# A change to a kernel

A Trainium2 kernel in Tile for eight cores. Each change is traced through the code before it is run; then its result is given, and at the end why.

## The inputs

From the reference program:

~~~python
D_MODEL = 2048
BATCH = 1
SEQ = 256
DEPTH = 1
GLA_HEADS = 4
GLA_DK = 128
GLA_DV = 256
GLA_RANK = 16
GLA_GATE_TEMP = 16.0
GLA_CHUNK = 64
GLA_K = GLA_HEADS * GLA_DK
GLA_V = GLA_HEADS * GLA_DV
MOBA_HEADS = 8
MOBA_HD = 128
MOBA_W = MOBA_HEADS * MOBA_HD
MOBA_BLOCK = 256
MOBA_TOPK = 3
MOBA_QCHUNK = 32
IN_SIZES = (GLA_K, GLA_K, GLA_V, GLA_V, GLA_RANK, MOBA_W, MOBA_W, MOBA_W, D_MODEL, D_MODEL)
IN_WIDTH = sum(IN_SIZES)
FFN_DIM = 5632
CONV_WIDTH = 3
N_MOD = 6
EPS = 1e-6
kernel_name = "hybrid_gla_moba_convffn_block"
_drawn_inputs = setup_float32
def setup_float32(seed: int = 0) -> dict:
    key = jax.random.key(0)
    ks = jax.random.split(key, 20)
    D, L = D_MODEL, DEPTH
    def w(k, shape, fan_in, s=1.0):
        return jax.random.normal(k, shape, jnp.float32) * (s * fan_in ** -0.5)
    def gain(k, shape):
        return 1.0 + 0.05 * jax.random.normal(k, shape, jnp.float32)
    return {
        "x": jax.random.normal(ks[0], (BATCH, SEQ, D), jnp.float32),
        "c": jax.random.normal(ks[1], (BATCH, D), jnp.float32),
        "w_ada": w(ks[2], (L, D, N_MOD * D), D, 0.5),
        "b_ada": 0.02 * jax.random.normal(ks[3], (L, N_MOD * D), jnp.float32),
        "g_pre_mix": gain(ks[4], (L, D)),
        "w_in": w(ks[5], (L, D, IN_WIDTH), D),
        "w_alpha_up": w(ks[6], (L, GLA_RANK, GLA_K), GLA_RANK),
        "b_alpha": 0.1 * jax.random.normal(ks[7], (L, GLA_K), jnp.float32),
        "g_gla_head": gain(ks[8], (L, GLA_DV)),
        "w_gla_out": w(ks[9], (L, GLA_V, D), GLA_V),
        "w_moba_out": w(ks[10], (L, MOBA_W, D), MOBA_W),
        "w_o": w(ks[11], (L, D, D), D),
        "g_post_mix": gain(ks[12], (L, D)),
        "g_pre_ffn": gain(ks[13], (L, D)),
        "w_up": w(ks[14], (L, D, 2 * FFN_DIM), D),
        "w_conv": w(ks[15], (L, CONV_WIDTH, 2 * FFN_DIM), CONV_WIDTH),
        "b_conv": 0.02 * jax.random.normal(ks[16], (L, 2 * FFN_DIM), jnp.float32),
        "w_down": w(ks[17], (L, FFN_DIM, D), FFN_DIM),
        "g_post_ffn": gain(ks[18], (L, D)),
    }
def setup_float32(seed=0):
    import zlib
    import numpy as np
    out = dict(_drawn_inputs(seed))
    spreads = {}
    factors = {'b_alpha': 4.361,
     'g_gla_head': 4.412,
     'g_post_mix': 3.842,
     'g_pre_ffn': 2.85,
     'b_conv': 7.648,
     'g_post_ffn': 4.078}
    for name, (base, spread) in spreads.items():
        noise = np.random.default_rng([zlib.crc32(name.encode()), seed]).standard_normal(out[name].shape)
        drawn = base * np.exp(spread * noise) if base else spread * noise
        out[name] = __import__('jax').numpy.asarray(drawn.astype(out[name].dtype))
    for name, factor in factors.items():
        out[name] = (out[name] * factor).astype(out[name].dtype)
    return out
def setup_inputs():
    return {k: jnp.asarray(v).astype(jnp.bfloat16) for k, v in setup_float32(0).items()}
~~~

## The kernel

This version passes the check below.

~~~python
from concourse import bass, mybir
from concourse.masks import make_identity
from concourse.replica_groups import get_cc_xor_peer_info
ALL = ("core_a", "core_b", "hbm")
QUAD = ("core_a", "core_b")
G8 = [list(range(8))]
F32 = mybir.dt.float32
BF = mybir.dt.bfloat16
ACT = mybir.ActivationFunctionType
OP = mybir.AluOpType
AX = mybir.AxisListType
ET = mybir.EngineType
D = 2048
T = 256
KT = 16
TOK = 32
HT = 16
TH = 128
EPS = 1e-6
FC = 704
BL = 32
NB = T // BL
CLAMP = 2.0**57
DEPTH = 4
def input_shard_spec():
    return {
        "b_alpha": (None, QUAD),
        "w_alpha_up": (None, None, QUAD),
        "w_gla_out": (None, None, ALL),
        "w_moba_out": (None, None, ALL),
        "w_o": (None, None, ALL),
        "w_down": (None, None, ALL),
    }
def kernel(tc, ins, outs):
    nc = tc.nc
    V, S, P, TE, SY = nc.vector, nc.scalar, nc.gpsimd, nc.tensor, nc.sync
    order_dep = mybir.DependencyInfo(mybir.DependencyClass.NoSync, mybir.DependencyReason.DATA)
    sync_dep = mybir.DependencyInfo(mybir.DependencyClass.Sync, mybir.DependencyReason.DATA)
    with tc.sbuf_pool(name="wt", bufs=1) as wp, tc.sbuf_pool(name="sb", bufs=1) as sp, tc.psum_pool(
        name="ps", bufs=8
    ) as pp, tc.manual_schedule(engines={ET.PE, ET.Activation, ET.DVE, ET.SP}):
        def bank(dt=F32):
            b = pp.tile([128, 512], F32, name="bank", tag="bank", bufs=6)
            return b if dt == F32 else b[:].bitcast(dt)
        def rows16(v):
            return v[:, :].rearrange("o (k p) -> (o k) p", p=128)
        S.preload_act_table_set("natural_log_exp_and_others")
        wo = wp.tile([128, KT, 256], BF, name="wo")
        SY.dma_start(out=wo[:, 0:6], in_=ins["w_o"][0, 0:768, :].rearrange("(k p) c -> p k c", p=128))
        pid = nc.snap(nc.partition_id())
        x_own = sp.tile([128, 2, 256], BF, name="x_own", tag="x_own")
        vec = sp.tile([44, 128], BF, name="vec")
        S.dma_start(out=vec[0:16, :], in_=rows16(ins["c"]))
        S.dma_start(out=vec[16:32, :], in_=rows16(ins["g_pre_mix"]))
        badar = ins["b_ada"][0, :].rearrange("(m r t p) -> m r t p", m=6, r=8, p=128)
        for t in range(2):
            S.dma_start(
                out=vec[32 + 6 * t : 38 + 6 * t, :],
                in_=badar[:, bass.ds(pid, 1), t, :].rearrange("m r p -> m (r p)"),
            )
        wga = sp.tile([128, 2, 16], BF, name="wga")
        S.dma_start(
            out=wga[:],
            in_=ins["w_in"][0, bass.ds(pid * 256, 256), 3072:3088].rearrange("(t p) c -> p t c", p=128),
        )
        h = SY.snap(pid // 2)
        par = nc.snap(pid % 2)
        stream, held, depth = [], [], [DEPTH]
        def load(dst, src):
            i = SY.dma_start(out=dst, in_=src)
            stream.append(i)
            if len(stream) > depth[0]:
                tc.add_manual_dep(i.ins, stream[-1 - depth[0]].ins.name, sync_dep, reason="bounded weight stream")
            while held:
                tc.add_manual_dep(i.ins, held.pop().ins.name, sync_dep, reason="an exchange goes first")
        def load_k(dst, src, piece=4):
            k = dst.shape[1]
            src = src.rearrange("(k p) c -> p k c", p=128)
            for a in range(0, k, piece):
                b = min(k, a + piece)
                load(dst[:, a:b, :], src[:, a:b, :])
        w_ada, w_in, w_up = ins["w_ada"], ins["w_in"], ins["w_up"]
        def ada_block(m, k0=0, t=None, k1=KT):
            t = t or wp.tile([128, KT, 256], BF, name=f"ada{m}", tag="blk", bufs=3)
            load_k(t[:, k0:k1], w_ada[0, k0 * 128 : k1 * 128, bass.ds(pid * 256 + m * D, 256)])
            return t
        ada1 = wp.tile([128, KT, 256], BF, name="ada1", tag="blk", bufs=3)
        load_k(ada1[:, 0:4], w_ada[0, 0:512, bass.ds(pid * 256 + D, 256)])
        SY.dma_start(
            out=x_own[:],
            in_=ins["x"][0, :, :].rearrange("(a r t) (g n) -> r (t g) a n", a=2, t=HT, g=8)[
                bass.ds(pid, 1)
            ].rearrange("r q a n -> q (r a) n"),
        )
        wa = {1: ada_block(1, 4, ada1), 0: ada_block(0)}
        ident = sp.tile([128, 128], BF, name="ident")
        make_identity(nc, ident[:])
        identf = sp.tile([128, 128], F32, name="identf")
        P.tensor_copy(identf[:], ident[:])
        gsum = sp.tile([128, HT, 8], F32, name="gsum")
        P.memset(gsum[:], 1.0 / D)
        P.affine_select(out=gsum[:], in_=gsum[:], compare_op=OP.is_ge, fill=0.0, base=0, pattern=[[-8, HT], [0, 8]], channel_multiplier=1)
        P.affine_select(out=gsum[:], in_=gsum[:], compare_op=OP.is_ge, fill=0.0, base=7, pattern=[[8, HT], [0, 8]], channel_multiplier=-1)
        ones = sp.tile([128, 128], BF, name="ones")
        P.memset(ones[:], 1.0 / 256)
        mneg = sp.tile([128, 128], BF, name="mneg")
        P.memset(mneg[:], 0.0)
        P.affine_select(out=mneg[:], in_=mneg[:], compare_op=OP.is_ge, fill=-1e30, base=0, pattern=[[-1, 128]], channel_multiplier=1)
        mtri = sp.tile([128, 128], F32, name="mtri")
        P.memset(mtri[:], 1.0)
        P.affine_select(out=mtri[:], in_=mtri[:], compare_op=OP.is_ge, fill=0.0, base=0, pattern=[[1, 128]], channel_multiplier=-1)
        zeros = sp.tile([128, T], F32, name="zeros")
        P.memset(zeros[:], 0.0)
        eps = sp.tile([128, 1], F32, name="eps")
        P.memset(eps[:], EPS)
        wgp = sp.tile([128, KT, 32], BF, name="wgp")
        P.memset(wgp[:], 0.0)
        wau4 = sp.tile([128, 128], BF, name="wau4")
        P.memset(wau4[:], 0.0)
        wau = sp.tile([16, 128], BF, name="wau")
        P.dma_start(out=wau[:], in_=ins["w_alpha_up"][0, :, :])
        vec2 = sp.tile([9, 128], BF, name="vec2")
        for i, g in enumerate(("g_post_mix", "g_pre_ffn", "g_post_ffn")):
            P.dma_start(out=vec2[2 * i : 2 * i + 2, :], in_=rows16(ins[g])[bass.ds(pid * 2, 2)])
        P.dma_start(out=vec2[6:8, :], in_=rows16(ins["g_gla_head"]))
        P.dma_start(out=vec2[8:9, :], in_=ins["b_alpha"][:, :])
        cvr = sp.tile([4, 2 * FC], BF, name="cvr")
        for i in range(2):
            P.dma_start(
                out=cvr[0:3, i * FC : (i + 1) * FC], in_=ins["w_conv"][0, :, bass.ds(pid * FC + i * 8 * FC, FC)]
            )
            P.dma_start(
                out=cvr[3:4, i * FC : (i + 1) * FC], in_=ins["b_conv"][:, bass.ds(pid * FC + i * 8 * FC, FC)]
            )
        def warm(n):
            b = bank()
            for _ in range(n):
                TE.matmul(b[:, 0:128], ident[:], ident[:], start=True, stop=True)
        def rstd(sums):
            w = sums.shape[1]
            b = bank()
            TE.matmul(b[:, 0:w], gsum[:].rearrange("p t g -> p (t g)"), sums, start=True, stop=True)
            r = sp.tile([128, 4], F32, name="rstd", tag="rstd", bufs=4)
            S.activation(r[:, 0:w], b[:, 0:w], ACT.Ln, bias=eps[:])
            S.activation(r[:, 2 : 2 + w], r[:, 0:w], ACT.Exp, scale=-0.5)
            return r[:, 2 : 2 + w]
        junk = sp.tile([128, 512], BF, name="junk", tag="junk")
        xs = sp.tile([128, 2], F32, name="xs")
        for a in range(2):
            S.activation(junk[:, a * 256 : (a + 1) * 256], x_own[:, a, :], ACT.Square, accum_out=xs[:, a : a + 1])
        r0 = rstd(xs[:])
        xn = sp.tile([128, 512], BF, name="xn")
        for a in range(2):
            V.tensor_scalar(xn[:, a * 256 : (a + 1) * 256], x_own[:, a, :], r0[:, a : a + 1], None, OP.mult)
        vps = bank(BF)
        TE.transpose(vps[:, 0:44], vec[:, :], ident[0:44, 0:44])
        vt = sp.tile([128, 44], F32, name="vt")
        V.tensor_copy(vt[:], vps[:, 0:44])
        ct = vt[:, 0:16]
        xps = bank(BF)
        for j in range(4):
            TE.transpose(xps[:, j * 128 : (j + 1) * 128], xn[:, j * 128 : (j + 1) * 128], ident[:])
        mine0 = sp.tile([128, 512], BF, name="mine0", tag="mine0")
        xall = sp.tile([128, 8, 512], BF, name="xall", tag="xall")
        for a in range(2):
            for j in range(2):
                V.tensor_tensor(
                    mine0[:].rearrange("p (g j a t) -> p a j g t", g=8, j=2, a=2)[:, a, j],
                    xps[:, (2 * a + j) * 128 : (2 * a + j + 1) * 128].rearrange("p (t g) -> p g t", g=8),
                    vt[:, 16 + j : 32 : 2].unsqueeze(2).to_broadcast([128, 8, HT]),
                    OP.mult,
                )
        ce = sp.tile([128, 16], F32, name="ce")
        S.activation(ce[:], ct, ACT.Exp, scale=-1.0)
        V.tensor_scalar_add(ce[:], ce[:], 1.0)
        V.reciprocal(ce[:], ce[:])
        cs = sp.tile([128, 16], BF, name="cs")
        V.tensor_tensor(cs[:], ct, ce[:], OP.mult)
        last_trigger = {}
        def exchange(dst, src, name, behind=(), after=None, **kw):
            block = nc.cur_bb.bb
            start = len(block.instructions)
            with tc.collective(replica_groups=G8, shared_outs=[dst], sems=1, stream=name) as cc:
                (recv,) = cc.sems
                inc = cc.remote_dma_broadcast_einops(dst, src, remote_sem=recv, **kw)
                made = [i for i in block.instructions[start:] if i.engine == ET.Pool]
                last_trigger[name] = made[-1]
                if after is not None:
                    tc.add_manual_dep(made[-1], after.ins.name, sync_dep, reason="weights go first")
                for other, whole in behind:
                    for i in made if whole else made[-1:]:
                        tc.add_manual_dep(i, last_trigger[other].name, order_dep, reason="order of the exchanges")
                cc.wait_inc(recv, inc, acquire=[dst])
        def gather(dst, src, name, behind=(), after=None):
            exchange(dst, src, name, behind, after, repeat="R p f -> S p R f")
        def scatter(dst, src, name):
            exchange(dst, src, name, rearrange="R p S f -> S p R f")
        modp = sp.tile([128, 44], F32, name="modp")
        def mods_mm(ms):
            b = bank()
            for m in ms:
                for t in range(2):
                    for k in range(KT):
                        TE.matmul(
                            b[:, 2 * m + t : 2 * m + t + 1],
                            wa[m][:, k, t * 128 : (t + 1) * 128],
                            cs[:, k : k + 1],
                            start=(k == 0),
                            stop=(k == KT - 1),
                        )
            return b
        def mods_add(ms, b):
            for m in ms:
                o = 2 * m if m < 2 else 2 * m + 32
                i = V.tensor_tensor(modp[:, o : o + 2], b[:, 2 * m : 2 * m + 2], vt[:, 32 + m : 39 + m : 6], OP.add)
            return i
        first_load = P.tensor_copy(modp[:, 4:36].rearrange("p (t c) -> p t c", t=2), wga[:])
        mb = mods_mm((1, 0))
        warm(28)
        gather(xall[:], mine0[:], "x")
        ready = mods_add((1, 0), mb)
        mall = sp.tile([128, 8, 36], F32, name="mall")
        gather(mall[:], modp[:, 0:36], "m")
        wproj = wp.tile([128, KT, 768], BF, name="wproj", tag="big")
        q4, hs = SY.snap(pid // 4), SY.snap(h % 2)
        c0 = SY.snap(q4 * 256 + hs * 512 + par * (q4 * 256 + 3088 - hs * 256))
        c2 = SY.snap(h * 256 + 2048 + par * (4112 - 2048))
        c3 = SY.snap(h * 256 + 1024 + par * (5136 - 1024))
        held.append(first_load)
        load_k(wproj[:, 0:4, 0:256], w_in[0, 0:512, bass.ds(c0, 256)])
        held.append(ready)
        load_k(wproj[:, 4:, 0:256], w_in[0, 512:, bass.ds(c0, 256)])
        load_k(wproj[:, :, 256:512], w_in[0, :, bass.ds(c2, 256)])
        load_k(wproj[:, :, 512:768], w_in[0, :, bass.ds(c3, 256)])
        wg = []
        for i in range(2):
            t = wp.tile([128, KT, 256], BF, name=f"wg{i}", tag=f"wg{i}")
            load_k(t, w_in[0, :, bass.ds(pid * 256 + 6160 + i * D, 256)])
            wg.append(t)
        wy = wp.tile([128, 2, 8, 256], BF, name="wy", tag="wy")
        load_k(wy[:, 0], ins["w_gla_out"][0, :, :])
        load_k(wy[:, 1], ins["w_moba_out"][0, :, :])
        for j in range(4):
            P.tensor_copy(wau4[32 * j : 32 * j + 16, :], wau[:])
        sc1 = sp.tile([128, KT], F32, name="sc1")
        sh1 = sp.tile([128, KT], F32, name="sh1")
        V.tensor_scalar_add(sc1[:].rearrange("p (c t) -> p c t", t=2), mall[:, :, 2:4], 1.0)
        V.tensor_copy(sh1[:].rearrange("p (c t) -> p c t", t=2), mall[:, :, 0:2])
        hT = sp.tile([128, KT, T], BF, name="hT", tag="hT")
        for k in range(KT):
            src = xall[:, :, k * TOK : (k + 1) * TOK].rearrange("p c (a t) -> p c a t", a=2)
            dst = hT[:, k, :].rearrange("p (a c t) -> p c a t", a=2, c=8)
            if k % 4 in (0, 2) or k == 3:
                V.tensor_scalar(dst, src, sc1[:, k : k + 1], sh1[:, k : k + 1], OP.mult, OP.add)
            elif k % 4 == 1:
                S.activation(dst, src, ACT.Identity, bias=sh1[:, k : k + 1], scale=sc1[:, k : k + 1])
            else:
                P.tensor_scalar(dst, src, sc1[:, k : k + 1], sh1[:, k : k + 1], OP.mult, OP.add)
        P.tensor_copy(
            wgp[:, :, 0:16].rearrange("p (c t) n -> p c t n", c=8), mall[:, :, 4:36].rearrange("p c (t n) -> p c t n", t=2)
        )
        vt2 = sp.tile([128, 9], F32, name="vt2")
        def more_columns():
            v2s = bank(BF)
            TE.transpose(v2s[:, 0:9], vec2[:, :], ident[0:9, 0:9])
            V.tensor_copy(vt2[:], v2s[:, 0:9])
        xc = sp.tile([128, 2, 256], BF, name="xc", tag="x_own")
        P.dma_start(out=xc[:], in_=ins["x"][0, :, bass.ds(pid * 256, 256)].rearrange("(u p) n -> p u n", p=128))
        tiles = [(0, j * 128, 128) for j in range(5)] + [(1, FC + j * 128, 128) for j in range(5)]
        cv = sp.tile([128, 11, 4], F32, name="cv")
        def conv_columns():
            cvb = bank(BF)
            for q in range(10):
                a = tiles[q][1]
                TE.transpose(cvb[:, q * 4 : q * 4 + 4], cvr[:, a : a + 128], ident[0:4, 0:4])
            TE.transpose(cvb[0:64, 40:44], cvr[:, 640:704], ident[0:4, 0:4])
            TE.transpose(cvb[64:128, 40:44], cvr[:, FC + 640 : FC + 704], ident[0:4, 0:4])
            V.tensor_copy(cv[:].rearrange("p a b -> p (a b)"), cvb[:, 0:44])
        def projT(b, w, half=None, start=True, stop=True):
            for k in range(KT):
                if k == KT // 2 and half:
                    half()
                TE.matmul(b, w(k), hT[:, k, :], start=(start and k == 0), stop=(stop and k == KT - 1))
        def col(a):
            return lambda k: wproj[:, k, a * 128 : (a + 1) * 128]
        vsb = sp.tile([128, 2, 256], BF, name="vsb")
        def values_mm(b, tt, k0=0, k1=KT):
            for k in range(k0, k1):
                TE.matmul(
                    b[:, 0:256],
                    hT[:, k, tt * 128 : (tt + 1) * 128],
                    wproj[:, k, 512:768],
                    start=(k == 0),
                    stop=(k == KT - 1),
                )
        sg = sp.tile([128, 2, 512], F32, name="sg")
        def gate_mm():
            for u in range(2):
                for a in range(2):
                    for t in range(2):
                        c = (2 * t + a) * TH
                        for k in range(KT):
                            TE.matmul(
                                gb[u][:, c : c + TH],
                                wg[a][:, k, t * 128 : (t + 1) * 128],
                                hT[:, k, u * TH : (u + 1) * TH],
                                start=(c == 0 and k == 0),
                                stop=(c == 3 * TH and k == KT - 1),
                            )
                            yield
        def fill(work, n=128):
            for _ in range(n):
                if next(work, 0) == 0:
                    break
        def sigmoid(dst, src):
            V.tensor_scalar(dst, src, -40.0, None, OP.max)
            S.activation(dst, dst, ACT.Exp, scale=-1.0)
            S.activation(dst, dst, ACT.Ln, bias=1.0)
            S.activation(dst, dst, ACT.Exp, scale=-1.0)
        mineo = sp.tile([128, 2, 2, TH], BF, name="mineo")
        def t1(name, w=T):
            return sp.tile([128, w], F32, name=name, tag="t1", bufs=8)
        def low_rank():
            gab = bank()
            for k in range(KT):
                j = k % 4
                TE.matmul(
                    gab[32 * j : 32 * j + 32, 0:T],
                    wgp[:, k, :],
                    hT[:, k, :],
                    start=(k < 4),
                    stop=(k >= KT - 4),
                    tile_position=(0, 32 * j),
                )
            gaT = sp.tile([128, T], BF, name="gaT", tag="junk")
            V.tensor_copy(gaT[:], gab[:, 0:T])
            return gaT
        gs = sp.tile([128, 512], F32, name="gs", tag="gs")
        def decay(zb, gr, bqk, qsend, qkp, hp, other):
            zab = t1("zab")
            S.activation(zab[:], zb[:, 0:T], ACT.Abs, bias=vt2[:, 8:9])
            zmn = t1("zmn")
            V.tensor_scalar(zmn[:], zb[:, 0:T], vt2[:, 8:9], 0.0, OP.add, OP.min)
            V.tensor_copy(qsend[:].unsqueeze(1), bqk[:, bass.ds(other, 1)])
            V.tensor_copy(qkp[:, 0:1], bqk[:, bass.ds(hp, 1)])
            S.activation(zab[:], zab[:], ACT.Exp, scale=-1.0)
            S.activation(zab[:], zab[:], ACT.Ln, bias=1.0)
            V.tensor_tensor(zmn[:], zmn[:], zab[:], OP.subtract)
            cb = t1("cb")
            V.tensor_tensor_scan(cb[:], zeros[:], zmn[:], 0.0, OP.add, OP.add)
            cr = sp.tile([128, NB], F32, name="cr")
            V.tensor_scalar(cr[:], cb[:, BL // 2 - 1 : T : BL], 1.0 / 16, None, OP.mult)
            qd = t1("qd")
            V.tensor_tensor(
                qd[:].rearrange("p (i t) -> p i t", i=NB),
                cb[:].rearrange("p (i t) -> p i t", i=NB),
                cb[:, BL // 2 - 1 : T : BL].unsqueeze(2).to_broadcast([128, NB, BL]),
                OP.subtract,
            )
            return cb, cr, qd
        def gla(bq, bk, b2, vb, b4, b5, b6, dec, work):
            cb, cr, qd = dec
            stb = [b4, b5]
            kds = []
            for i in range(NB):
                n = (i + 1) * BL
                kd = sp.tile([128, T], F32, name="kd", tag="kd", bufs=NB)
                S.activation(kd[:, 0:n], cb[:, 0:n], ACT.Exp, bias=cr[:, i : i + 1], scale=-1.0 / 16)
                kds.append(kd)
                if i == 3:
                    S.activation(qd[:], qd[:], ACT.Exp, scale=1.0 / 16)
            gq = t1("gq")
            S.activation(gq[:].unsqueeze(1), qkp[:, bass.ds(hp, 1)], ACT.Copy, scale=128.0**-0.5)
            S.activation(gs[:], gs[:], ACT.Exp, scale=-1.0)
            S.activation(gs[:], gs[:], ACT.Ln, bias=1.0)
            qt = sp.tile([128, T], BF, name="qt")
            V.scalar_tensor_tensor(qt[:], qd[:], CLAMP, gq[:], OP.min, OP.mult)
            gk = t1("gk")
            V.tensor_copy(gk[:].unsqueeze(1), qkp[:, bass.ds(other, 1)])
            values_mm(vb, 0)
            S.copy(vsb[:, 0], vb[:, 0:256])
            S.activation(gs[:], gs[:], ACT.Exp, scale=-1.0)
            gs4 = gs[:].rearrange("p (a u t) -> p u a t", a=2, u=2)
            b24 = b2[:].rearrange("p (a u t) -> p u a t", a=2, u=2)
            vb1 = b6
            ktls = []
            def keys(i):
                n = (i + 1) * BL
                kd = kds[i]
                ktl = sp.tile([128, T], BF, name="ktl", tag="ktl", bufs=6)
                V.scalar_tensor_tensor(ktl[:, 0:n], kd[:, 0:n], CLAMP, gk[:, 0:n], OP.min, OP.mult)
                ktls.append(ktl)
            def scores(i):
                n = (i + 1) * BL
                ktl = ktls[i]
                u = i // 4
                for jt in range(u + 1):
                    m = min(128, n - jt * 128)
                    TE.matmul(
                        stb[u][0:m, jt * 128 + (i % 4) * BL : jt * 128 + (i % 4 + 1) * BL],
                        ktl[:, jt * 128 : jt * 128 + m],
                        qt[:, i * BL : (i + 1) * BL],
                        start=True,
                        stop=True,
                    )
            at = sp.tile([128, 3, 128], BF, name="at")
            def outputs(u):
                ob = vb if u else bq
                for dv in range(2):
                    for jt in range(u + 1):
                        TE.matmul(
                            ob[:, dv * TH : (dv + 1) * TH],
                            vsb[:, jt, dv * 128 : (dv + 1) * 128],
                            at[:, u + jt, :],
                            start=(jt == 0),
                            stop=(jt == u),
                        )
                osq = sp.tile([128, T], BF, name="osq", tag="osq", bufs=2)
                S.activation(osq[:], ob[:, 0:T], ACT.Square)
                gu = gs4[:, u]
                for dv in range(2):
                    V.scalar_tensor_tensor(
                        gu[:, dv], ob[:, dv * TH : (dv + 1) * TH], vt2[:, 6 + dv : 7 + dv], gu[:, dv], OP.mult, OP.mult
                    )
                return osq, gu
            def finish(u, osq, gu):
                rb = stb[u]
                for dv in range(2):
                    TE.matmul(rb[:, 0:TH], ones[:], osq[:, dv * TH : (dv + 1) * TH], start=(dv == 0), stop=(dv == 1))
                rs = t1("rs", TH)
                S.activation(rs[:], rb[:, 0:TH], ACT.Ln, bias=eps[:])
                S.activation(rs[:], rs[:], ACT.Exp, scale=-0.5)
                V.tensor_tensor(mineo[:, u], gu, rs[:].unsqueeze(1).to_broadcast([128, 2, TH]), OP.mult)
            for i in range(5):
                keys(i)
            values_mm(vb1, 1, 0, 2)
            for i in range(4):
                fill(work, i)
                scores(i)
                values_mm(vb1, 1, 2 + i, 3 + i)
            keys(5)
            V.tensor_tensor(at[:, 0], stb[0][:, 0:128], mtri[:], OP.mult)
            V.tensor_tensor(gs4[:, 0], b24[:, 0], gs4[:, 0], OP.mult)
            keys(6)
            scores(4)
            values_mm(vb1, 1, 6, 10)
            o0 = outputs(0)
            scores(5)
            keys(7)
            V.tensor_tensor(gs4[:, 1], b24[:, 1], gs4[:, 1], OP.mult)
            values_mm(vb1, 1, 10, 13)
            scores(6)
            finish(0, *o0)
            values_mm(vb1, 1, 13)
            fill(work, 6)
            scores(7)
            S.copy(vsb[:, 1], vb1[:, 0:256])
            S.copy(at[:, 1], stb[1][:, 0:128])
            V.tensor_tensor(at[:, 2], stb[1][:, 128:256], mtri[:], OP.mult)
            fill(work, 12)
            o1 = outputs(1)
            fill(work, 12)
            finish(1, *o1)
            fill(work, 28)
        def moba(bq, bk, b2, vb, b4, b5, b6, work):
            sc = 128.0**-0.5
            mq = sp.tile([128, 512], BF, name="mq")
            mk = sp.tile([128, 512], BF, name="mk")
            V.tensor_copy(mk[:], b2[:])
            for a, b in enumerate((bq, bk)):
                S.copy(mq[:, a * T : (a + 1) * T], b[:, 0:T])
            pts = sp.tile([128, 3, 2, 128], BF, name="pts")
            pns = []
            values_mm(vb, 0)
            for it in (0, 1):
                n = (it + 1) * 128
                sb = b5 if it else b4
                for a in range(2):
                    TE.matmul(
                        sb[:, a * T : a * T + n],
                        mq[:, a * T + it * 128 : a * T + (it + 1) * 128],
                        mk[:, a * T : a * T + n],
                        start=True,
                        stop=False,
                    )
                    TE.matmul(sb[:, a * T + n - 128 : a * T + n], ident[:], mneg[:], start=False, stop=True)
                st = sp.tile([128, 8], F32, name="st", tag="st", bufs=2)
                s3 = sb[:].rearrange("p (a n) -> p a n", a=2)[:, :, 0:n]
                V.tensor_reduce(st[:, 0:2], s3, AX.X, OP.max)
                V.tensor_scalar(st[:, 2:4], st[:, 0:2], -sc, None, OP.mult)
                ss = sp.tile([128, 2, T], F32, name="ss", tag="kd2", bufs=2)
                for a in range(2):
                    S.activation(
                        ss[:, a, 0:n], s3[:, a], ACT.Exp, bias=st[:, 2 + a : 3 + a], scale=sc, accum_out=st[:, 4 + a : 5 + a]
                    )
                pns.append((it, n, st, ss))
            S.copy(vsb[:, 0], vb[:, 0:256])
            vb1 = b6
            values_mm(vb1, 1)
            for it, n, st, ss in pns:
                V.reciprocal(st[:, 6:8], st[:, 4:6])
                pn = sp.tile([128, 2, T], BF, name="pn", tag="pn", bufs=2)
                V.tensor_tensor(
                    pn[:, :, 0:n], ss[:, :, 0:n], st[:, 6:8].unsqueeze(2).to_broadcast([128, 2, n]), OP.mult
                )
                ptb = (vb if it else bq)[:].bitcast(BF)
                fill(work, 7 * it)
                for jt in range(it + 1):
                    for a in range(2):
                        q = jt * 2 + a
                        TE.transpose(ptb[:, q * 128 : (q + 1) * 128], pn[:, a, jt * 128 : (jt + 1) * 128], ident[:])
                ptf = pts[:].rearrange("p q a i -> p q (a i)")
                if it == 0:
                    V.tensor_copy(ptf[:, 0], ptb[:, 0:256])
                else:
                    for jt in range(2):
                        S.copy(ptf[:, 1 + jt], ptb[:, jt * 256 : (jt + 1) * 256])
                if it == 1:
                    V.tensor_copy(vsb[:, 1], vb1[:, 0:256])
                fill(work, 12)
                mob = b4 if it else b2
                for a in range(2):
                    for jt in range(it + 1):
                        TE.matmul(
                            mob[:, a * TH : (a + 1) * TH],
                            vsb[:, jt, a * 128 : (a + 1) * 128],
                            pts[:, it + jt, a, :],
                            start=(jt == 0),
                            stop=(jt == it),
                        )
                S.copy(mineo[:, it].rearrange("p a t -> p (a t)"), mob[:, 0:T])
            fill(work, 33)
        gb = [pp.tile([128, 512], F32, name=f"gb{a}", tag="gbank", bufs=2) for a in range(2)]
        bq = bank()
        bk = bq[:, T:512]
        projT(bq[:, 0:T], col(0), stop=False)
        gaT = low_rank()
        more_columns()
        zb = bank()
        projT(
            bk, col(1), lambda: TE.matmul(zb[:, 0:T], wau4[:], gaT[:], start=True, stop=True), start=False
        )
        hp = nc.snap((pid // 2) % 2)
        other = nc.snap(1 - hp)
        bqk = bq[:].rearrange("p (a t) -> p a t", a=2)
        qsend = sp.tile([128, T], BF, name="qsend", tag="t1", bufs=8)
        qkp = sp.tile([128, 2, T], BF, name="qkp", tag="gtr")
        b2 = bank()
        dec = decay(zb, b2, bqk, qsend, qkp, hp, other)
        with tc.collective(replica_groups=G8, shared_outs=[qkp[:, 1]], sems=1, stream="qk") as cc:
            (recv,) = cc.sems
            for arm in tc.SwitchCoreId([ET.Pool]):
                peer = get_cc_xor_peer_info(arm.logical, 2, node_id_4=arm.node_id_4)
                cc.remote_dma(
                    qkp[:, 1],
                    qsend[:],
                    remote_sem=recv,
                    pid=peer.peer_pid,
                    routing_id=peer.peer_routing_id,
                    dma_engine_mask=peer.peer_dma_mask,
                )
            cc.wait_inc(recv, 16, acquire=[qkp[:, 1]])
        projT(b2[:, 0:T], col(2), stop=False)
        projT(b2[:, T:512], col(3), start=False)
        vb = gb[1]
        b4, b5, b6 = (bank() for _ in range(3))
        for b, n in ((gb[0], 1), (vb, 1), (b4, 128), (b5, 256), (b6, 1)):
            V.memset(b[:, 0:n], 0.0)
        V.tensor_scalar(gs[:], b2[:], -40.0, None, OP.max)
        with tc.If(par == 0) as which:
            work = gate_mm()
            gla(bq, bk, b2, vb, b4, b5, b6, dec, work)
        with which.Else():
            work = gate_mm()
            moba(bq, bk, b2, vb, b4, b5, b6, work)
        oall2 = sp.tile([128, 2, 8, 2 * TH], BF, name="oall", tag="xall")
        oall = [oall2[:, u] for u in range(2)]
        for u in range(2):
            gather(oall[u], mineo[:, u].rearrange("p a t -> p (a t)"), f"o{u}")
        sigmoid(sg[:, 0, :], gb[0][:])
        wa[2] = ada_block(2)
        load_k(wo[:, 6:], ins["w_o"][0, 768:, :], 5)
        mg = sp.tile([128, 2, 2, TH], BF, name="mg")
        mgall = wp.tile([128, 2, 8, 2 * TH], BF, name="mgall", tag="big")
        sg5 = sg[:].rearrange("p u (t a n) -> p u t a n", t=2, a=2)
        def mix(u):
            ends = []
            for t in range(2):
                b = bank()
                for a in range(2):
                    for i in range(8):
                        TE.matmul(
                            b[:, a * TH : (a + 1) * TH],
                            wy[:, a, i, t * 128 : (t + 1) * 128],
                            oall[u][:, 2 * (i // 2) + a, (i % 2) * TH : (i % 2 + 1) * TH],
                            start=(i == 0),
                            stop=(i == 7),
                        )
                sgt = sg5[:, u, t]
                ends.append(V.tensor_tensor(sgt, b[:, 0 : 2 * TH].rearrange("p (a n) -> p a n", a=2), sgt, OP.mult))
                V.tensor_tensor(mg[:, u, t, :], sgt[:, 0], sgt[:, 1], OP.add)
            gather(mgall[:, u], mg[:, u].rearrange("p t n -> p (t n)"), f"mg{u}")
            held.append(ends[0])
        def spread(colv):
            cw = sp.tile([128, 2, 128], F32, name="cw", tag="junk")
            V.tensor_copy(cw[:], colv.unsqueeze(2).to_broadcast([128, 2, 128]))
            return cw
        def own_row(dst, cw):
            b = bank()
            for j in range(2):
                TE.matmul(b[:, j * 128 : (j + 1) * 128], cw[:, j], identf[:], start=True, stop=True)
            S.copy(dst, b[:, 0:256])
        def square(src, q):
            sqj = sp.tile([128, 256], BF, name="sqj", tag="junk2")
            return S.activation(sqj[:], src, ACT.Square, accum_out=q)
        def gained(src, gain):
            yg = sp.tile([128, 256], F32, name="yg", tag="yg", bufs=2)
            V.tensor_tensor(yg[:], src, gain, OP.mult)
            return yg
        def power(src):
            r = sp.tile([128, 2], F32, name="pw", tag="pw", bufs=4)
            S.activation(r[:, 0:1], src, ACT.Ln, bias=eps[:], scale=1.0 / D)
            S.activation(r[:, 1:2], r[:, 0:1], ACT.Exp, scale=-0.5)
            return r[:, 1:2]
        st = sp.tile([128, 2, 4], F32, name="st1")
        stall = sp.tile([128, 2, 8, 4], F32, name="stall")
        tot = sp.tile([128, 2, 4], F32, name="tot")
        gtr = sp.tile([128, 256], F32, name="gtr", tag="gtr")
        gtc = sp.tile([128, 6], F32, name="gtc")
        x1 = sp.tile([128, 2, 256], F32, name="x1", tag="gs")
        xn2 = sp.tile([128, 2, 256], BF, name="xn2", tag="xn")
        mineh = sp.tile([128, 2, 256], BF, name="mineh", tag="mine0")
        hall = wp.tile([128, 2, 8, 256], BF, name="hall", tag="wg0")
        wup = wp.tile([128, KT, 2 * FC], BF, name="wup")
        for u in range(2):
            square(xc[:, u, :], st[:, u, 3:4])
        def product(u):
            b = bank()
            for k in range(KT):
                TE.matmul(
                    b[:, 0:256],
                    mgall[:, u, k // 2, (k % 2) * TH : (k % 2 + 1) * TH],
                    wo[:, k, :],
                    start=(k == 0),
                    stop=(k == KT - 1),
                )
            return b[:, 0:256]
        def cross(u, yg):
            j2 = sp.tile([128, 256], BF, name="j2", tag="junk3")
            return V.scalar_tensor_tensor(j2[:], yg[:], 2.0, xc[:, u, :], OP.mult, OP.mult, accum_out=st[:, u, 2:3])
        def sums(u):
            V.tensor_reduce(tot[:, u], stall[:, u].rearrange("p c s -> p s c"), AX.X, OP.add)
            return power(tot[:, u, 0:1])
        def second(u, yg, r):
            ms = sp.tile([128, 2], F32, name="ms", tag="ms", bufs=2)
            V.tensor_scalar(ms[:, 0:1], tot[:, u, 1:2], r, tot[:, u, 2:3], OP.mult, OP.add)
            V.tensor_scalar(ms[:, 1:2], ms[:, 0:1], r, tot[:, u, 3:4], OP.mult, OP.add)
            V.tensor_scalar_max(ms[:, 1:2], ms[:, 1:2], 0.0)
            r2 = power(ms[:, 1:2])
            V.scalar_tensor_tensor(x1[:, u, :], yg[:], r, xc[:, u, :], OP.mult, OP.add)
            return r2
        def turned(u):
            hps = [bank(BF)[:, 0:128] for _ in range(2)]
            for j in range(2):
                TE.transpose(hps[j], xn2[:, u, j * 128 : (j + 1) * 128], ident[:])
            return hps
        def hand_out(u, hps):
            V.tensor_scalar(mineh[:, u, 0:128], hps[0], gtc[:, 2:3], gtc[:, 4:5], OP.mult, OP.add)
            S.activation(mineh[:, u, 128:256], hps[1], ACT.Identity, bias=gtc[:, 5:6], scale=gtc[:, 3:4])
            gather(hall[:, u], mineh[:, u], f"h{u}")
        def load_up(a, b, piece, which=(1, 0)):
            for i in which:
                load_k(
                    wup[:, :, i * FC + a : i * FC + b],
                    w_up[0, :, bass.ds(pid * FC + (i * 8 * FC + a), b - a)],
                    piece,
                )
        def mods(m):
            mods_add((m,), mods_mm((m,)))
        fill(work, 4)
        mix(0)
        wa[4] = ada_block(4)
        fill(work)
        sigmoid(sg[:, 1, :], gb[1][:])
        mods(2)
        V.tensor_tensor(gtc[:, 0:2], modp[:, 36:38], vt2[:, 0:2], OP.mult)
        cw = spread(gtc[:, 0:2])
        mix(1)
        wa[3] = ada_block(3, k1=4)
        own_row(gtr[:], cw)
        y0 = product(0)
        early = square(y0, st[:, 0, 0:1])
        yg0 = gained(y0, gtr[:])
        square(yg0[:], st[:, 0, 1:2])
        late = cross(0, yg0)
        gather(stall[:, 0], st[:, 0], "st0")
        held.append(early)
        ada_block(3, 4, wa[3], 8)
        held.append(late)
        ada_block(3, 8, wa[3])
        warm(12)
        conv_columns()
        warm(12)
        y1 = product(1)
        b4, b3 = mods_mm((4,)), mods_mm((3,))
        r2 = second(0, yg0, sums(0))
        yg1 = gained(y1, gtr[:])
        square(y1, st[:, 1, 0:1])
        V.tensor_scalar(xn2[:, 0, :], x1[:, 0, :], r2, None, OP.mult)
        square(yg1[:], st[:, 1, 1:2])
        cross(1, yg1)
        gather(stall[:, 1], st[:, 1], "st1")
        V.scalar_tensor_tensor(gtc[:, 2:4], b4[:, 8:10], 1.0, vt[:, 36:43:6], OP.add, OP.add)
        V.tensor_tensor(gtc[:, 4:6], b3[:, 6:8], vt[:, 35:42:6], OP.add)
        V.tensor_tensor(gtc[:, 2:4], gtc[:, 2:4], vt2[:, 2:4], OP.mult)
        hps = turned(0)
        hand_out(0, hps)
        load_up(384, FC, 3)
        warm(40)
        tiles = [(0, j * 128, 128) for j in range(5)] + [(1, FC + j * 128, 128) for j in range(5)]
        wmix = wp.tile([128, KT, 128], BF, name="wmix")
        def up_mm(dst, q, us, start=False, stop=False, ks=range(KT)):
            for k in ks:
                TE.matmul(
                    dst[:, us.start * TH : us.stop * TH].rearrange("p (u t) -> p u t", t=TH),
                    wmix[:, k, :] if q == 10 else wup[:, k, tiles[q][1] : tiles[q][1] + 128],
                    hall[:, us, k // 2, (k % 2) * TH : (k % 2 + 1) * TH],
                    start=start and k == 0,
                    stop=stop and k == KT - 1,
                )
        up = [pp.tile([128, 512], F32, name=f"up{a}", tag="gbank", bufs=2) for a in range(2)]
        place = {9: up[0][:, 0:T], 8: up[0][:, T:512], 4: up[1][:, 0:T], 3: up[1][:, T:512]}
        halves = slice(0, 1), slice(1, 2)
        r2 = second(1, yg1, sums(1))
        held.append(V.tensor_scalar(xn2[:, 1, :], x1[:, 1, :], r2, None, OP.mult))
        def up_two(a, b, ks):
            for k in ks:
                up_mm(place[a], a, halves[0], start=True, ks=(k,))
                up_mm(place[b], b, halves[0], ks=(k,))
        up_two(9, 8, range(3))
        hps = turned(1)
        hand_out(1, hps)
        up_two(9, 8, range(3, KT))
        S.preload_act_table_set("gelu_apprx_tanh_and_others")
        depth[0] = 6
        load_up(0, 384, 3)
        wa[5] = ada_block(5)
        wd = wp.tile([128, 44, 256], BF, name="wd", tag="big")
        wdr = ins["w_down"][0, :, :].rearrange("(c f) n -> f c n", c=8)
        order = (4, 3, 5, 2, 1, 0)
        for j in order:
            if j == 5:
                for q in range(2):
                    load(wd[64 * q : 64 * q + 64, 40:44, :], wdr[640:704, q:8:2])
                continue
            for c in (0, 4):
                load(wd[:, 8 * j + c : 8 * j + c + 4, :], wdr[j * 128 : (j + 1) * 128, c : c + 4])
        def mixed_tile():
            for a in range(2):
                V.tensor_copy(wmix[:, :, a * 64 : (a + 1) * 64], wup[:, :, a * FC + 640 : (a + 1) * FC])
        def conv(b, q):
            o = t1("cvo")
            S.activation(o[:], b, ACT.Identity, bias=cv[:, q, 3:4], scale=cv[:, q, 2:3])
            for d in (1, 2):
                V.scalar_tensor_tensor(o[:, d:], b[:, 0 : T - d], cv[:, q, 2 - d : 3 - d], o[:, d:], OP.mult, OP.add)
            return o
        act = sp.tile([128, 6, T], BF, name="act")
        acts = {}
        for a, tag in (((4, 3), "wg1"), ((5, 2), "wy"), ((1, 0), "wo")):
            n = 9 if a[0] == 5 else 8
            t = wp.tile([128, n + 8, T], BF, name=f"act{tag}", tag=tag)
            acts[a[0]], acts[a[1]] = t[:, 0:n], t[:, n : n + 8]
        up_two(4, 3, range(9))
        up_mm(place[9], 9, halves[1])
        up_mm(place[8], 8, halves[1], stop=True)
        up_mm(place[4], 4, halves[0], ks=range(9, KT))
        up_mm(place[4], 4, halves[1])
        up_mm(place[3], 3, halves[0], ks=range(9, KT))
        up_mm(place[3], 3, halves[1], stop=True)
        mixed_tile()
        gates = {}
        gates = {}
        def share(j):
            if j == 5:
                S.copy(act[64:128, 5, :], act[0:64, 5, :])
                for q in range(2):
                    p = slice(64 * q, 64 * q + 64)
                    gather(acts[5][p, 1 - q : 9 - q], act[p, 5, :], f"act5{q}")
            elif j < 2:
                gather(acts[j][:, :, 0:TH], act[:, j, 0:TH], f"act{j}")
            else:
                gather(acts[j], act[:, j, :], f"act{j}")
        def gelu(dst, src):
            lastg.append(S.activation(dst, src, ACT.Gelu_apprx_tanh))
        def stages(q, o):
            if q == 10:
                gg = t1("gg")
                def both():
                    gelu(gg[0:64, :], o[64:128, :])
                    V.tensor_tensor(act[0:64, 5, :], o[0:64, :], gg[0:64, :], OP.mult)
                    share(5)
                return both
            if q >= 5:
                gates[q - 5] = gg = t1("gg")
                return lambda: gelu(gg[:], o[:])
            def product():
                V.tensor_tensor(act[:, q, :], o[:], gates[q][:], OP.mult)
                share(q)
            return product
        lastg, behind = [], []
        for q in (9, 8, 4, 3, 10, 7, 6, 5, 2, 1, 0):
            if q not in place:
                place[q] = bank()[:, 0:T]
                up_mm(place[q], q, slice(0, 2), start=True, stop=True)
            rest = stages(q, conv(place[q], q))
            for late in behind:
                late()
            behind = [rest] if q >= 5 else []
            if q < 5:
                rest()
        pre = S.preload_act_table_set("natural_log_exp_and_others")
        tc.add_manual_dep(pre.ins, lastg[-1].ins.name, sync_dep, reason="table after the last gelu")
        fin = sp.tile([128, 2, 256], BF, name="fin")
        oa = sp.tile([128, 2, 8, 256], BF, name="oa", tag="xall")
        gt2r = sp.tile([128, 256], F32, name="gt2r", tag="gtr")
        sd = sp.tile([128, 2], F32, name="sd")
        sdall = sp.tile([128, 2, 8], F32, name="sdall")
        yb = [bank()[:, 0:256] for _ in range(2)]
        def down(j, u, c0=0, c1=8):
            for c in range(c0, c1):
                if j == 5 and c % 2 == 0:
                    continue
                TE.matmul(
                    yb[u],
                    acts[j][:, c, u * TH : (u + 1) * TH],
                    wd[:, 40 + c // 2 if j == 5 else 8 * j + c, :],
                    start=(j == order[0] and c == 0),
                    stop=(j == order[-1] and c == 7),
                )
        for j in (1, 0):
            gather(acts[j][:, :, TH:], act[:, j, TH:], f"act{j}b", [("act0", False)], stream[-4])
        mods(5)
        V.tensor_tensor(gtc[:, 0:2], modp[:, 42:44], vt2[:, 4:6], OP.mult)
        cw = spread(gtc[:, 0:2])
        ygs = {}
        def squares(u):
            square(yb[u], sd[:, u : u + 1])
            gather(sdall[:, u].unsqueeze(2), sd[:, u : u + 1], f"sd{u}", [("act0", True)])
        def rows(u):
            ss = sp.tile([128, 1], F32, name="ss1", tag="ss1", bufs=2)
            V.tensor_reduce(ss[:], sdall[:, u], AX.X, OP.add)
            return power(ss[:])
        def last(u, yg, r):
            return V.scalar_tensor_tensor(fin[:, u, :], yg[:], r, x1[:, u, :], OP.mult, OP.add)
        def spread_out(u, p):
            gather(oa[p : p + 64, u], fin[p : p + 64, u, :], f"out{u}{p}", [("act0", True), ("sd1", False)])
        def store(u, p):
            return SY.dma_start(
                out=outs[0][0, u * TH + p : u * TH + p + 64, :], in_=oa[p : p + 64, u].rearrange("p c n -> p (c n)")
            )
        for j in (4, 3, 5):
            for u in range(2):
                down(j, u)
        own_row(gt2r[:], cw)
        for j, u in ((2, 0), (2, 1), (1, 0), (0, 0)):
            down(j, u)
        squares(0)
        yg0 = gained(yb[0], gt2r[:])
        for j in (1, 0):
            down(j, 1)
        last(0, yg0, rows(0))
        squares(1)
        for p in (0, 64):
            spread_out(0, p)
        store(0, 0)
        yg1 = gained(yb[1], gt2r[:])
        done = last(1, yg1, rows(1))
        for p in (0, 64):
            spread_out(1, p)
        tc.add_manual_dep(store(0, 64).ins, done.ins.name, sync_dep, reason="an exchange goes first")
        for p in (0, 64):
            store(1, p)
~~~

## The check

Each version is built for the chip and then run in the instruction-level simulator with its race detector on. The run must end, and the outputs must be finite and agree with the reference within bounds. A version can fail by a data race, a semaphore race, a deadlock, NaN or inf, wrong values, a read of memory that it has not written, or a refusal by the build. The simulator fills memory that was never written with NaN and refuses most reads of bytes that still belong to an earlier tile. Tile gives a tile its slot at its first write; tiles of one tag take their slots in the order in which the code first writes them, while other ready work may be reordered; a deadlock over slots is found when the kernel is built.

## Change 1, to the kernel above

~~~diff
--- before.py
+++ after.py
@@ -1,6 +1,7 @@
 from concourse import bass, mybir
 from concourse.masks import make_identity
-from concourse.replica_groups import get_cc_xor_peer_info
+from concourse.libnrt import CoreAddress, get_dma_mask_from_physical
+from concourse.replica_groups import get_cc_xor_peer_info, logical_to_physical_core_id
 ALL = ("core_a", "core_b", "hbm")
 QUAD = ("core_a", "core_b")
 G8 = [list(range(8))]
@@ -852,8 +853,24 @@
             return power(ss[:])
         def last(u, yg, r):
             return V.scalar_tensor_tensor(fin[:, u, :], yg[:], r, x1[:, u, :], OP.mult, OP.add)
-        def spread_out(u, p):
-            gather(oa[p : p + 64, u], fin[p : p + 64, u, :], f"out{u}{p}", [("act0", True), ("sd1", False)])
+        def to_root(cc, u):
+            for arm in tc.SwitchCoreId([ET.Pool]):
+                rank = arm.logical % 8
+                phys = [
+                    logical_to_physical_core_id(arm.logical - rank + r, arm.node_id_4) for r in range(8)
+                ]
+                masks = [get_dma_mask_from_physical(p, phys[0]) for p in phys]
+                root = CoreAddress.from_physical(phys[0])
+                cc.remote_dma(
+                    oa[:, u, rank],
+                    fin[:, u],
+                    remote_sem=cc.sems[u],
+                    pid=root.pnc,
+                    routing_id=root.rid,
+                    dma_engine_mask=masks[rank],
+                )
+                if rank == 0:
+                    cc.wait_inc(cc.sems[u], sum(m.bit_count() for m in masks), acquire=[oa[:, u]])
         def store(u, p):
             return SY.dma_start(
                 out=outs[0][0, u * TH + p : u * TH + p + 64, :], in_=oa[p : p + 64, u].rearrange("p c n -> p (c n)")
@@ -870,13 +887,17 @@
             down(j, 1)
         last(0, yg0, rows(0))
         squares(1)
-        for p in (0, 64):
-            spread_out(0, p)
-        store(0, 0)
-        yg1 = gained(yb[1], gt2r[:])
-        done = last(1, yg1, rows(1))
-        for p in (0, 64):
-            spread_out(1, p)
-        tc.add_manual_dep(store(0, 64).ins, done.ins.name, sync_dep, reason="an exchange goes first")
-        for p in (0, 64):
-            store(1, p)
+        block = nc.cur_bb.bb
+        start = len(block.instructions)
+        with tc.collective(replica_groups=G8, shared_outs=[oa[:]], sems=2, stream="out") as cc:
+            for i in block.instructions[start:]:
+                if i.engine == ET.Pool:
+                    tc.add_manual_dep(i, last_trigger["act0"].name, order_dep, reason="order of the exchanges")
+            to_root(cc, 0)
+            for p in (0, 64):
+                store(0, p)
+            yg1 = gained(yb[1], gt2r[:])
+            last(1, yg1, rows(1))
+            to_root(cc, 1)
+            for p in (0, 64):
+                store(1, p)
~~~

### Trace

1. The diff, hunk by hunk.
 - Imports: `CoreAddress`, `get_dma_mask_from_physical` and `logical_to_physical_core_id` are added.
 - `spread_out(u, p)`, a gather of 64 partitions of `fin` into `oa` on every core, becomes `to_root(cc, u)`: a `SwitchCoreId` on Pool, one `remote_dma` per arm into `oa[:, u, rank]`, and a `wait_inc` under `if rank == 0`.
 - Tail: four collectives, one semaphore each, become one collective "out" with `sems=2` and `shared_outs=[oa[:]]`. Both `last` calls and all four `store` calls are kept. The manual dependency of `store(0, 64)` on `done` is dropped.
 - No tile, tag or bank is added. `oa` keeps tag "xall", held earlier by `xall` and `oall2`.

2. Shapes and operands. `oa` is [128, 2, 8, 256] BF, so `oa[:, u, rank]` is [128, 256]. `fin[:, u]` is [128, 256] BF. For u=0, rank 0 fills block 0 and rank 7 fills block 7; u=1 uses the second half. Eight blocks of 256 columns make 2048, the width that `store` flattens with `p c n -> p (c n)`. Both sides lie in SBUF, which DMA may access. The column order is core order, the same as in the old gather with `repeat="R p f -> S p R f"`. Shapes close.

3. Are the source bytes written in time? `last(0, yg0, rows(0))` writes `fin[:, 0]` before `to_root(cc, 0)`, and `last(1, yg1, rows(1))` precedes `to_root(cc, 1)`. The DMA names `fin[:, u]` as its source, so the dependency is visible. Closed.

4. Semaphore counts. Sends for u=0 increment `cc.sems[0]` and sends for u=1 increment `cc.sems[1]`. Can an early u=1 completion fill the u=0 wait? No, the semaphores differ. Several DMAs share one semaphore, and the Trainium skill's DMA page warns that only the full count means the data has landed. Root waits for `sum(m.bit_count() for m in masks)`, the sum over all eight senders, itself included; any smaller subset stays below that total. The passing `qk` exchange waits for 16 with `peer.peer_dma_mask`. Whether a send increments once per mask bit is decided inside `remote_dma`, which is not printed. If it does, the total is met exactly once per u. This stays unverified and carries no finding.

5. Can root's Pool wait hold up something its peers need? Root blocks in its u=0 arm until eight `fin[:, 0]` blocks arrive. On rank 3 that block needs `rows(0)`, which needs every core's `sd0`. Root's own `last(0)` needs the same `sd0`, and root's own send precedes its wait, so root's `sd0` has already gone out.
 Does `fin[:, 0]` anywhere need `act1b`, `act0b` or `sd1`? `down(1, 0)` and `down(0, 0)` read columns 0 to TH, delivered by `act1` and `act0`; the later half is read only by `down(j, 1)`. On ScalarE `squares(1)` is written after `rows(0)`, and on VectorE `last(0)` precedes the u=1 work. So u=0 finishes without the u=1 exchanges, and a blocked root Pool closes no cycle. For u=1, `sd1` must have gone out before root's own `last(1)`. No deadlock shows.

6. The dropped dependency of `store(0, 64)` on `done` was labelled "an exchange goes first" and only delayed an SP queue item. The store reads `oa`, not `fin`, and its output rows differ from those of the other stores. Its removal affects timing alone. The `act0` order is reapplied by the loop over `block.instructions[start:]` for Pool instructions made at entry. The `sd1` order is gone, and step 5 does not need it.

7. Who writes `oa` on each core? In the arm for rank r the only data movement is `cc.remote_dma(oa[:, u, rank], fin[:, u], ...)` with `root = CoreAddress.from_physical(phys[0])`. The routing names `phys[0]` in every arm:
 - rank 0: destination core 0, block 0;
 - rank 3: destination core 0, block 3;
 - rank 7: destination core 0, block 7.
 Core 0 receives eight blocks per u. Cores 1 to 7 receive none. No other line in the new tail writes `oa`.

8. Who reads `oa` on each core? `store(u, p)` stands outside any arm or `if rank == 0`: `for p in (0, 64): store(0, p)` and the same for u=1. Eight cores run `SY.dma_start(out=outs[0][...], in_=oa[p : p + 64, u]...)`. On core 3, `store(0, 0)` reads 64 partitions × 2048 columns of `oa` on core 3.
 Does a wait on core 3 at least let data arrive? The `wait_inc` with `acquire=[oa[:, u]]` exists only in arm 0, and nothing would arrive if core 3 waited.

9. What do those bytes hold? Tag "xall" sits in a pool with `bufs=1`, so `oa` takes over the slot of `oall2`, which the `o0` and `o1` gathers filled on every core and `mix` read. On core 3 the bytes are therefore old attention outputs belonging to the tile `oall`. The simulator refuses most reads of bytes still belonging to an earlier tile. If ownership is cleared on handover instead, the bytes count as never written. In the passing version each core had its own `oa` filled by the broadcast before the store; that writer has been removed for seven cores.

10. Could building one program for all cores hide this? Tile may take the acquire in arm 0 as the write that precedes the store, so the build need not complain. At run time only core 0 takes arm 0, and the fault appears in the simulator. A check that looked only at core 0's output would not remove the reads on the other cores.

11. Is core 0 itself sound? Its acquire covers `oa[:, u]`, all eight blocks, and its stores come after it through that acquire. Its slot is offered to peers through `shared_outs=[oa[:]]`. With the count of step 4 correct, core 0's result is right.

12. Weighing. The missing writer on cores 1 to 7 holds on every schedule, and `store(0, 0)` meets it first on such a core, as a read of another tile's bytes. Wrong values or NaN would be its later form if the read were allowed. The mask count and an output check tolerant of the other cores remain as uncertainty. Forecast: the run is refused on a read of `oa` that was never filled on a non-root core.

Verdict before the run: it reads memory that it has not written, or goes out of bounds (chance of passing: 23 in 100).

### Result

The version read memory that it had not written, or went out of bounds.

~~~text
concourse.bass_interp.WorkerFailure: Worker process crashed during simulation: 2 (exit code 1), 3 (exit code 1), 4 (exit code 1), 5 (exit code 1), 6 (exit code 1), 7 (exit code 1)
Worker 2 raised RuntimeError: Attempt to read data for sbuf tensor oa_2321 (id: 149) accessed memory that's potentially conflicting with
- oall_1421 (line 577, id: 91)
(The other workers' errors are in this exception's `raised`, and on stderr.)
~~~

## Trying a fix

Steps 7 to 9 found this fault: worker 2, tensor `oa_2321` (id 149), the bytes of `oall_1421` (line 577, id 91). `store` is to run only where `to_root` delivers, on core 0.

~~~diff
--- before.py
+++ after.py
@@ -895,9 +895,9 @@
                     tc.add_manual_dep(i, last_trigger["act0"].name, order_dep, reason="order of the exchanges")
             to_root(cc, 0)
-            for p in (0, 64):
-                store(0, p)
             yg1 = gained(yb[1], gt2r[:])
             last(1, yg1, rows(1))
             to_root(cc, 1)
-            for p in (0, 64):
-                store(1, p)
+        with tc.If(pid == 0):
+            for u in range(2):
+                for p in (0, 64):
+                    store(u, p)
~~~

Only core 0 reads `oa`, after the collective, and its four stores wait for the counts acquired in arm 0. The other cores receive no data and read none. The `If` follows the form already used for `par`. The risks are a check that compares the output of every core, the mask total of step 4, and an acquire in one arm serving a read under another branch. The first weighs most, yet passing is somewhat likelier. Chance of passing: 60 in 100.

The patched version passed the check.

The pass bears out that the reads of `oa` on cores without a sender were the fault, and that the check accepts stores on core 0 alone; the patched version was not run on a chip. The patch cures the fault and keeps the send to one core. It also moves `store(0, p)`, which now follows `last(1, ...)` and the second send in the code. No run shows that this move was needed, since it was not tested apart from the `If`.

## Why change 1 failed

The deciding rule, that most reads of bytes of an earlier tile are refused, is the checker's; that seven cores lack a writer comes from the code. The earlier kernel was protected by its broadcast gather, which filled `oa` on every core before the stores. On a chip (not run) the other cores would store stale attention outputs into `outs[0]`; if each core has its own `outs[0]` and only core 0's counted, the stray reads would be harmless.

The trace in hindsight. Steps 7 to 9 decided it.

Step 5 is false in "Root blocks in its u=0 arm until eight `fin[:, 0]` blocks arrive": `cc.wait_inc` here executes nothing and holds no engine; later accesses to `oa` on that core wait. The no-deadlock conclusion survives.

Step 8 is right that the `wait_inc` stands only in arm 0, but leaves out its effect after the join: a read there waits for the largest total over the arms, and the join pads the other arms up to it. So a store on core 3 is let through although nothing arrives.

Step 4 left open what `remote_dma` adds per mask bit; the patched version keeps that sum and passes, so the simulator accepts it. Step 10's doubt is settled: the build went through and the simulator refused the read. Step 11's soundness of core 0 fits its absence from the crash list and the pass. Worker 8 is absent from that list too, though the code gives it the same read; why is not shown.

To carry over. When a broadcast to all cores becomes a send to one, check that every later read of the destination, here each store, runs only on the core that receives the data, or reads bytes that something else has written on its own core to that same tile, not to an earlier one.
